# A change to a kernel

A Trainium2 kernel in raw Bass. Each change is traced through the code before it is run; then its result is given, and at the end why.

## The inputs

From the reference program:

~~~python
D_MODEL = 1024
BATCH = 1
SEQ = 256
DEPTH = 1
N_MIXERS = 2
ATT_HEADS = 8
ATT_HEAD_DIM = D_MODEL // ATT_HEADS
MOBA_BLOCK = 256
MOBA_TOPK = 3
MOBA_QUERY_CHUNK = 32
MLSTM_HEADS = 8
MLSTM_DV = D_MODEL // MLSTM_HEADS
MLSTM_DQK = MLSTM_DV // 2
MLSTM_CHUNK = 64
GATE_SOFTCAP = 15.0
D_FF = 4 * D_MODEL
RMS_EPS = 1e-6
N_ATTN_LAYERS = (DEPTH + N_MIXERS - 1) // N_MIXERS
N_MLSTM_LAYERS = DEPTH // N_MIXERS
DEPTH_2 = 2
N_A_LAYERS = DEPTH_2 // 2
N_B_LAYERS = DEPTH_2 - N_A_LAYERS
HGRN_EXPAND = 128
HGRN_HEADS = D_MODEL // HGRN_EXPAND
HGRN_DK = HGRN_EXPAND
HGRN_DV = D_MODEL // HGRN_HEADS
HGRN_D_KEY = HGRN_HEADS * HGRN_DK
HGRN_D_VAL = HGRN_HEADS * HGRN_DV
HGRN_CHUNK = 64
NSA_HEADS = 16
NSA_KV_HEADS = 4
NSA_GROUP = NSA_HEADS // NSA_KV_HEADS
NSA_HEAD_DIM = D_MODEL // NSA_HEADS
NSA_Q_WIDTH = NSA_HEADS * NSA_HEAD_DIM
N_BRANCH = 3
CMP_BLOCK = 32
CMP_STRIDE = 16
CMP_HIDDEN = 256
SEL_BLOCK = 64
N_SELECT = 16
WINDOW = 512
Q_BLOCK = 128
ROPE_THETA = 10000.0
def setup_inputs(seed=0):
    out = dict(first_inputs(seed))
    for name, value in second_inputs(seed + 1).items():
        if name != "x":
            out[name + "_2"] = value
    return out
def setup_inputs(seed=0):
    import zlib
    import numpy as np
    out = dict(_drawn_inputs(seed))
    spreads = {}
    factors = {'ada_b_2': 3.36,
     'norm_mix_2': 8.0,
     'norm_ffn_2': 8.0,
     'hgrn_out_norm_2': 8.0,
     'kv_ada_b_2': 8.0,
     'kv_norm_2': 28.311,
     'nsa_k_norm_2': 28.271,
     'cmp_pos_2': 34.426,
     'nsa_q_norm_2': 28.24}
    for name, (base, spread) in spreads.items():
        noise = np.random.default_rng([zlib.crc32(name.encode()), seed]).standard_normal(out[name].shape)
        drawn = base * np.exp(spread * noise) if base else spread * noise
        out[name] = __import__('jax').numpy.asarray(drawn.astype(out[name].dtype))
    for name, factor in factors.items():
        out[name] = (out[name] * factor).astype(out[name].dtype)
    return out
~~~

## The kernel

This version passes the check below. Parts that the changes do not touch are left out, as marked.

~~~python
from contextlib import ExitStack
import numpy as np
import concourse.bass as bass
from concourse import mybir
F32 = mybir.dt.float32
F32R = mybir.dt.float32r
BF16 = mybir.dt.bfloat16
ALU = mybir.AluOpType
ACT = mybir.ActivationFunctionType
AX = mybir.AxisListType.X
P = 128
T = 256
TT = T // P
D = 1024
KD = D // P
H1, DH1 = 8, 128
FF1 = 4 * D
HH, DK = 8, 128
LEVELS = [64, 32, 16, 8, 4, 2, 1]
NL = len(LEVELS)
HIN_ORDER = (1, 0, 3, 2)
NH, NKV, NG, DN = 16, 4, 4, 64
FFN = -(-8 * D // (3 * 256)) * 256
CB, CS = 32, 16
NCMP = T // CS - CB // CS + 1
# ... lines 26 to 28 left out
N_QKV, N_ACC, N_FF1, N_HIN, N_FF2, N_KV, N_Q = 3, 1, FF1 // 512, 4, FFN // 256, 2, 1
# ... lines 30 to 32 left out
Q_HIN = Q_FF1 + N_FF1
Q_HOUT = Q_HIN + N_HIN
# ... lines 35 to 41 left out
G_HIN = 2 * N_QKV
G_KV = G_HIN + 2 * N_HIN
# ... lines 44 to 51 left out
A_HIN = A_FF1 + N_FF1 - 1
A_HOUT = A_HIN + N_HIN
# ... lines 54 to 58 left out
def constants():
    t = np.arange(P)
    ident = np.eye(P, dtype=np.float32)
# ... lines 62 to 67 left out
    for i, m in enumerate(LEVELS):
        mid = x // (2 * m) * (2 * m) + m
        second = x >= mid
# ... lines 71 to 103 left out
def build(nc, a, out):
    with ExitStack() as ctx:
        def sb(name, shape, dt=F32):
            return ctx.enter_context(nc.sbuf_tensor(name, shape, dt))
        def sem(name):
            return ctx.enter_context(nc.semaphore(name))
# ... lines 110 to 112 left out
        adaw = sb("adaw", [P, 2, 2048])
        adaacc = sb("adaacc", [P, 512])
        xhi = sb("xhi", [P, KD, T], F32R)
        xlo = sb("xlo", [P, KD, T], F32R)
        hhi = sb("hhi", [P, 4, T], F32R)
        hlo = sb("hlo", [P, 4, T], F32R)
# ... lines 119 to 132 left out
        onb = sb("onb", [P, DK])
# ... lines 134 to 138 left out
        psum = ctx.enter_context(nc.psum_tensor("psum", [P, 8, 512], F32))
# ... lines 140 to 142 left out
        ident = cst("ident")
        def area(lo, *shape):
            n = int(np.prod(shape))
            v = arena[:, lo:lo + n]
            if len(shape) == 1:
                return v
            names = "abcde"[:len(shape)]
            return v.rearrange(f"p ({' '.join(names)}) -> p {' '.join(names)}", **{k: s for k, s in zip(names, shape)})
# ... lines 151 to 167 left out
        hin = area(0, 4, TT, D)
        hk = area(8192, TT, D)
        lev = area(10240, LEV_W)
        ML = lev[:, 0:(NL + 2) * P].rearrange("p (l t) -> p l t", t=P)
        MK = lev[:, (NL + 2) * P:LEV_W].bitcast(mybir.dt.uint32).rearrange("p (l t) -> p l t", t=P // 2)
        identm = ident.bitcast(mybir.dt.uint32)
        spare = adaw[:].rearrange("p j n -> p (j n)")
        def levels(x, n):
            return x.rearrange("p (l t) -> p l t", l=n)
        ee = [area(11776, NL + 1, P), area(12800, NL + 1, P)]
        qe = [[area(13824, NL, P), area(14720, NL, P)], [levels(spare[:, 1024 * j:1024 * j + 1024], NL + 1) for j in range(2)]]
        ke = [levels(spare[:, 2048 + 768 * j:2816 + 768 * j], NL - 1) for j in range(2)]
        qkTh = [area(15616, 2, T), adaacc[:].rearrange("p (j t) -> p j t", j=2)]
        am = [area(16128, 3, P), gain_b[:, 0:384].rearrange("p (j t) -> p j t", j=3)]
        ke7 = [gain_b[:, 384:512], gain_b[:, 768:896]]
# ... lines 183 to 189 stand in the diff
        nqT = area(5120, 8, T)
        nkT = area(7168, 2, NKV, T)
        nqrT = area(9216, 8, T)
        nt1 = area(11264, 2048)
        kt2 = area(11264, 2, NKV, P)
        fl = area(5120, 2, CB // 2, NCMP, NKV)
        pT2 = area(5120, 2, 384)
# ... lines 197 to 214 left out
        raw_full = [sem(f"raw_full{s}") for s in range(4)]
        hi_ready = [sem(f"hi_ready{s}") for s in range(4)]
        lo_ready = [sem(f"lo_ready{s}") for s in range(4)]
        used = [sem(f"used{s}") for s in range(4)]
        ada_full = [sem(f"ada_full{s}") for s in range(2)]
        ada_used = [sem(f"ada_used{s}") for s in range(2)]
        ada_step, ada_turned, ada_saved = sem("ada_step"), sem("ada_turned"), sem("ada_saved")
        consts_in, x_in, vec_in = sem("consts_in"), [sem(f"x_in{i}") for i in range(TT)], sem("vec_in")
        vec_turned, vec_saved, c_ready, ones_set = sem("vec_turned"), sem("vec_saved"), sem("c_ready"), sem("ones_set")
        gain_in = sem("gain_in")
        n_sq, n_rstd, n_y, n_turned, n_affine, n_hi, n_x = [sem("n_" + s) for s in ("sq", "rstd", "y", "turned", "affine", "hi", "x")]
        aff_ready = sem("aff_ready")
        p_sq, p_rstd, p_res = [sem("p_" + s) for s in ("sq", "rstd", "res")]
        evac_a, evac_d = sem("evac_a"), sem("evac_d")
        acc_done = sem("acc_done")
        act_done, gate_done, h_turned, h_sq, h_hi, h_lo = [sem(s) for s in ("act_done", "gate_done", "h_turned", "h_sq", "h_hi", "h_lo")]
        bg_turned, bg_saved = sem("bg_turned"), sem("bg_saved")
        a_qk, a_qks, a_s, a_m, a_e, a_pt, a_pts, a_o, a_os = [sem("a_" + s) for s in ("qk", "qks", "s", "m", "e", "pt", "pts", "o", "os")]
        t_turned, t_hi, t_x = sem("t_turned"), sem("t_hi"), sem("t_x")
        lev_in, onb_in, dist_in, bias_ready = sem("lev_in"), sem("onb_in"), sem("dist_in"), sem("bias_ready")
# ... lines 235 to 241 stand in the diff
        dve, actc, poolc = sem("dve_chain"), sem("act_chain"), sem("pool_chain")
        k_ = {n: sem("k_" + n) for n in ("even", "evens", "wgh", "wgl", "flat", "hid", "hidst", "hidT", "hids", "kc", "kcs", "sq", "rs", "kcd", "kct", "kcts",
                                         "vb", "vbs", "krope", "kT", "kTs", "g", "gs", "qsq", "qn", "qT", "qTs", "qr", "qrT", "qrTs",
                                         "cs", "cm", "ce", "cp", "cT", "cTs", "co", "cos")}
        w_s, w_m, w_e, w_pt, w_pts, w_o, w_os = [sem("w_" + s) for s in ("s", "m", "e", "pt", "pts", "o", "os")]
        out_done = sem("out_done")
        def wait(eng, s, v):
            if not isinstance(v, int) or v > 0:
                eng.wait_ge(s, v)
# ... lines 251 to 259 left out
        def _(sp):
            def free_slot(s, n):
                if isinstance(n, int) and n == Q_CMP + 1:
                    sp.wait_ge(used[s], n)
                elif not isinstance(n, int) or n > 0:
                    wait(sp, hi_ready[s], n)
                    wait(sp, lo_ready[s], n)
            def wide(w, s, n, nb, width=512):
# ... lines 268 to 270 left out
                sp.dma_start(dst, v[:, :, bass.ds(nb * width, width)]).then_inc(raw_full[s], 32)
            def deep(w, s, n, g, kt=2):
# ... lines 273 to 275 left out
                sp.dma_start(dst, v[:, bass.ds(g * kt, kt), :]).then_inc(raw_full[s], 32)
            def gated(w, s, n, fb):
# ... lines 278 to 280 left out
                sp.dma_start(dst[:, :, 0:256], v[:, :, bass.ds(fb * 256, 256)]).then_inc(raw_full[s], 16)
                sp.dma_start(dst[:, :, 256:512], v[:, :, bass.ds(fb * 256 + FFN, 256)]).then_inc(raw_full[s], 16)
            def ada(w, half, m, nb):
                if not isinstance(m, int) or m > 0:
                    sp.wait_ge(ada_used[half], m)
                v = w.rearrange("(h kt p) n -> h p kt n", h=2, p=P)[half]
                dst = adaw[:, half, :].rearrange("p (k n) -> p k n", k=4)
                sp.dma_start(dst, v[:, :, bass.ds(nb * 512, 512)]).then_inc(ada_full[half], 16)
# ... lines 289 to 349 left out
            def mlp2(layer, q0, t, ada_a=None, last=False):
                up2, dn2 = a["ffn_w_in_2"][layer], a["ffn_w_out_2"][layer]
                if not last:
                    gated(up2, 0, t + q0 + 1, t + 1)
                if ada_a:
                    ada(ada_a[0], 0, ada_a[1], ada_a[2])
                    ada(ada_a[0], 1, ada_a[1], ada_a[2])
                if not last:
                    gated(up2, 1, t + q0 + 1, t + 1)
                deep(dn2, 2, t + q0, 2 * t, kt=1)
# ... lines 360 to 366 stand in the diff
            f2a = A_F2A - 1
            for t in (1, 2):
                mlp2(0, Q_F2A, t, (a["ada_w_2"][2], t + f2a, t + f2a - M_L2))
            with sp.Fori(M_KV - f2a, M_L3 - f2a) as t:
                mlp2(0, Q_F2A, t, (a["kv_ada_w_2"], t + f2a, t - (M_KV - f2a)))
            with sp.Fori(M_L3 - f2a, N_FF2 - 1) as t:
                mlp2(0, Q_F2A, t, (a["ada_w_2"][3], t + f2a, t - (M_L3 - f2a)))
# ... lines 374 to 400 left out
            for i in range(TT):
                sp.wait_ge(p_res, 11 + i)
                sp.dma_start(out[0].rearrange("(i p) d -> p i d", p=P)[:, i, :], res[:, i, :]).then_inc(out_done, 16)
            sp.wait_ge(out_done, 32)
        @block.gpsimd
        def _(pool):
            gp = nc.gpsimd
            chain = Chain(pool, poolc)
# ... lines 409 to 444 left out
            for n in range(2 * HH):
# ... lines 446 to 451 left out
                kT = qkTh[h % 2][:, 1, i * P:(i + 1) * P]
# ... lines 453 to 463 left out
            with nc.allow_non_contiguous_dma(reason="small operands"):
# ... lines 465 to 467 left out
                gp.dma_start(wgs, a["nsa_w_q_2"][0].rearrange("(k p) n -> p k n", p=P)[:, :, D:D + 48]).then_inc(nsa_in, 16)
# ... lines 469 to 477 left out
        def _(act):
            sc = nc.scalar
            chain = Chain(act, actc)
            def split(s, n, width=2048):
                act.wait_ge(raw_full[s], 32 * n + 32)
                if not isinstance(n, int) or n > 0:
                    act.wait_ge(used[s], n)
                sc.copy(whi[:, s, 0:width], raw[:, s, 0:width]).then_inc(hi_ready[s], 1)
# ... lines 486 to 490 left out
            def norm_high(k):
                for b in range(4):
                    act.wait_ge(n_affine, 4 * k + b + 1)
                    sc.copy(xhi[:, 2 * b:2 * b + 2, :], xf[:, 2 * b:2 * b + 2, :]).then_inc(n_hi, 1)
            def post(k):
                for i in range(TT):
                    if i == 0:
                        act.wait_ge(acc_done, k + 1)
                    else:
# ... lines 500 to 509 stand in the diff
            for i in range(TT):
                act.wait_ge(x_in[i], 16)
                sc.activation(y[:, i, :], res[:, i, :], ACT.Square, accum_out=ss[:, i:i + 1]).then_inc(n_sq, 1)
            act.wait_ge(vec_turned, 1)
            sc.copy(vcol[:], psum[:, 0, 0:96]).then_inc(vec_saved, 1)
            sc.copy(bcol[:], psum[:, 0, 128:128 + 112]).then_inc(vec_saved, 1)
# ... lines 516 to 534 left out
            for h in range(H1 + 1):
                if h < H1:
# ... lines 537 to 540 left out
                    sc.copy(qkT[:, h % 2, T:2 * T], psum[:, h % 2, T:2 * T]).then_inc(a_qks, 1)
# ... lines 542 to 557 left out
            def mlp1(t, first=False):
                split(0, t + (Q_FF1 + 1))
                act.wait_ge(used[1], t + (Q_FF1 + 1))
# ... lines 561 to 565 left out
                for b in range(2):
# ... lines 567 to 570 left out
                    sc.copy(hhi[:, 2 * b:2 * b + 2, :], sq[:, 2 * b:2 * b + 2, :]).then_inc(h_hi, 1)
# ... lines 572 to 581 left out
            def act_of(t):
                sec = HIN_ORDER[t]
                act.wait_ge(evac_d, G_HIN + 2 * t + 2)
                act.wait_ge(evac_a, G_HIN + 2 * t + 2)
                x = hin[:, sec, :, :]
                if sec == 1:
                    chain(sc.activation(tmp, x, ACT.Abs))
                    chain(sc.activation(tmp, tmp, ACT.Exp, scale=-1.0))
                    chain(sc.activation(tmp, tmp, ACT.Ln, bias=1.0))
# ... lines 591 to 621 stand in the diff
                    act.wait_ge(r_z, n - 1)
# ... lines 623 to 630 stand in the diff
                for i in range(TT):
                    ins = sc.activation(hsq[:, i, :], psum[:, 7, (1 + i) * P:(2 + i) * P], ACT.Square,
                                        accum_out=hs[:, 8 * i + h:8 * i + h + 1])
# ... lines 634 to 652 stand in the diff
            split(2, Q_F2A, 1024)
            split(3, Q_F2A, 1024)
            def mlp2(t, q0, hb, first=False, nxt=2048, last=False):
                if not last:
                    split(0, t + (q0 + 1), nxt)
                act.wait_ge(used[1], t + (q0 + 1))
                for i in range(TT):
                    sc.activation(sil[:, i, :], psum[:, 4 + i, 0:256], ACT.Silu).then_inc(act_done, 1)
                if not last:
# ... lines 662 to 665 left out
                sc.copy(hhi[:, 0:2, :], psum[:, 6, :].rearrange("p (k t) -> p k t", k=2)).then_inc(h_hi, 1)
# ... lines 667 to 684 left out
            act.wait_ge(used[3], Q_NQ)
# ... lines 686 to 689 left out
            sc.copy(kt2.rearrange("p j h m -> p j (h m)"), psum[:, 5:7, :]).then_inc(k_["evens"], 1)
# ... lines 691 to 719 left out
            for i in range(TT):
                last = sc.activation(pc[:, i, :, 0:NCMP], pc[:, i, :, 0:NCMP], ACT.Exp)
# ... lines 722 to 748 left out
        def _(v):
            ve = nc.vector
            chain = Chain(v, dve)
            def split(s, n, width=2048):
                v.wait_ge(hi_ready[s], n + 1)
                ve.tensor_tensor(wlo[:, s, 0:width], raw[:, s, 0:width], whi[:, s, 0:width].bitcast(F32),
                                 ALU.subtract).then_inc(lo_ready[s], 1)
            def ada(m, half):
                v.wait_ge(ada_full[half], 16 * m + 16)
                for k in range(4):
                    w = adaw[:, half, k * 512:(k + 1) * 512]
                    c = cact[:, 4 * half + k:4 * half + k + 1]
                    if k:
                        v.wait_ge(ada_step, 6 * m + 3 * half + k)
                    elif half:
                        v.wait_ge(ada_used[0], m + 1)
                    elif not isinstance(m, int) or m > 0:
                        v.wait_ge(ada_turned, m)
                    if half == 0 and k == 0:
                        ins = ve.tensor_scalar(adaacc[:], w, c, None, ALU.mult)
                    else:
                        ins = ve.scalar_tensor_tensor(adaacc[:], w, c, adaacc[:], ALU.mult, ALU.add)
                    ins.then_inc(ada_used[half] if k == 3 else ada_step, 1)
            def ada_save(m, bank=7):
                v.wait_ge(ada_turned, m + 1)
                ve.tensor_copy(adacol[:, bass.ds(m * 4, 4)], psum[:, bank, 0:4]).then_inc(ada_saved, 1)
            def mods(key, gain, upto, n=24):
                c = LCOL[key]
                v.wait_ge(ada_saved, upto)
                v.wait_ge(vec_saved, 2)
                ve.tensor_tensor(adacol[:, c:c + n], adacol[:, c:c + n], bcol[:, c:c + n], ALU.add).then_inc(aff_ready, 1)
# ... lines 780 to 784 left out
            def norm(k, j, shift=True):
                for i in range(TT):
                    v.wait_ge(n_rstd, 2 * j + i + 1)
                    ve.tensor_scalar(y[:, i, :], res[:, i, :], rstd[:, i:i + 1], None, ALU.mult).then_inc(n_y, 1)
# ... lines 789 to 793 left out
            def affine(k, j, b, shift=True):
                v.wait_ge(n_turned, 4 * j + b + 1)
                for q in range(2):
                    kt = 2 * b + q
                    src = psum[:, 4 + b, q * T:(q + 1) * T]
                    if shift:
                        ins = ve.tensor_scalar(xf[:, kt, :], src, gs[:, kt:kt + 1], sh[:, kt:kt + 1], ALU.mult, ALU.add)
                    else:
                        ins = ve.tensor_scalar(xf[:, kt, :], src, gs[:, kt:kt + 1], None, ALU.mult)
                ins.then_inc(n_affine, 1)
            def low(k, b):
# ... lines 805 to 815 stand in the diff
            def residual(k):
                if k < 2:
                    v.wait_ge(gain_in, 16 * k + 16)
                else:
                    v.wait_ge(bg_saved, k - 1)
                for i in range(TT):
                    if i == 0:
                        v.wait_ge(acc_done, k + 1)
                    else:
                        v.wait_ge(used[3], ACC_END[k] + 1)
# ... lines 826 to 832 left out
                    ve.tensor_tensor(res[:, i, :], res[:, i, :], y[:, i, :], ALU.add).then_inc(p_res, 1)
# ... lines 834 to 894 left out
            def mlp1(t, first=False):
# ... lines 896 to 903 left out
                for b in range(2):
                    v.wait_ge(h_hi, 2 * t + b + 1)
                    ve.tensor_tensor(hlo[:, 2 * b:2 * b + 2, :], sq[:, 2 * b:2 * b + 2, :],
                                     hhi[:, 2 * b:2 * b + 2, :].bitcast(F32), ALU.subtract).then_inc(h_lo, 1)
                if not first:
                    split(3, t + Q_FF1)
            mlp1(0, True)
            with v.Fori(1, N_FF1) as t:
                mlp1(t)
            split(2, Q_HIN)
            mods(0, VR["mix2"], 6)
            residual(1)
# ... lines 916 to 927 stand in the diff
                        ada(A_HIN + t, 1)
                    elif t < N_HIN - 1:
                        split(3, Q_HIN + t + 1)
                ada_save(A_HIN + t)
                if t == 1:
# ... lines 933 to 969 stand in the diff
                for h in (2 * p, 2 * p + 1):
                    for i in range(TT):
                        o = hin[:, 0, i, h * DK:(h + 1) * DK]
                        ins = ve.scalar_tensor_tensor(o, o, hs[:, 16 + 8 * i + h:17 + 8 * i + h], hin[:, 3, i, h * DK:(h + 1) * DK],
                                                      ALU.mult, ALU.mult)
# ... lines 975 to 993 stand in the diff
            split(0, Q_F2A)
            split(1, Q_F2A)
            ada_save(A_HOUT)
            gate_save(0)
            residual(2)
            gate_save(1)
# ... lines 1000 to 1002 left out
            def mlp2(t, q0, hb, gb, m=None, first=False, nxt=2048, last=False):
# ... lines 1004 to 1007 left out
                for i in range(TT):
                    v.wait_ge(act_done, 2 * t + (gb + 16 + i + 1))
                    ve.tensor_tensor(gat[:, i, :], sil[:, i, :], psum[:, 4 + i, 256:512], ALU.mult).then_inc(gate_done, 1)
# ... lines 1011 to 1019 left out
                ve.tensor_tensor(hlo[:, 0:2, :], psum[:, 6, :].rearrange("p (k t) -> p k t", k=2),
                                 hhi[:, 0:2, :].bitcast(F32), ALU.subtract).then_inc(h_lo, 1)
# ... lines 1022 to 1214 left out
        def _(pe):
            te = nc.tensor
            def mm(dst, lhsT, rhs, start=True, stop=True, open_=False):
                return te.matmul(dst, lhsT, rhs, start=start, stop=stop, skip_group_check=open_)
            def three(dst, lhi, llo, s, c0, n, start, stop, open_=False):
                wh, wl = whi[:, s, c0:c0 + n], wlo[:, s, c0:c0 + n]
                mm(dst, lhi, wh, start, False, open_)
                mm(dst, lhi, wl, False, False, open_)
                return mm(dst, llo, wh, False, stop, open_)
            def norm(j, ada_upto=0, gates=0):
                wait(pe, ada_saved, ada_upto)
                wait(pe, bg_saved, gates)
                for i in range(TT):
                    pe.wait_ge(n_y, 2 * j + i + 1)
                    for kt in range(KD):
                        b, q = kt // 2, kt % 2
# ... lines 1231 to 1248 stand in the diff
                        pe.wait_ge(evac_d, g + p - 1)
                    for half in range(2):
                        s = 2 * p + half
                        item_ready(s, n)
                        if fresh is not None and p == 0:
                            pe.wait_ge(n_x, 4 * fresh + 2 * half + 2)
                        for i in range(TT):
                            for k in range(4):
                                kt = 4 * half + k
# ... lines 1258 to 1264 stand in the diff
                    for i in range(TT):
                        for f in range(2):
                            for k in range(2):
                                kt = 2 * s + k
                                ins = three(psum[:, 2 * i + f, :], xhi[:, kt, i * P:(i + 1) * P], xlo[:, kt, i * P:(i + 1) * P],
                                            s, k * D + f * 512, 512, kt == 0, kt == KD - 1)
# ... lines 1271 to 1277 stand in the diff
            def ada(m, bank=7):
                pe.wait_ge(ada_used[1], m + 1)
                for c in range(4):
                    ins = mm(psum[:, bank, c:c + 1], adaacc[:, c * P:(c + 1) * P], ones[:])
                ins.then_inc(ada_turned, 1)
            def gate(key, k, bank=4):
                pe.wait_ge(aff_ready, ("order", 0, 1, 2, "kv", 3).index(key))
                wait(pe, bg_saved, k)
                for kt in range(KD):
# ... lines 1287 to 1295 left out
            te.transpose(psum[:, 0, 128:240], vrow2[0:112, :], ident[0:112, 0:112]).then_inc(vec_turned, 1)
# ... lines 1297 to 1301 left out
            with pe.Fori(1, N_QKV) as t:
                project(t + Q_QKV, 2 * t)
                pe.wait_ge(ada_saved, t + A_QKV)
                ada(t + A_QKV)
            pe.wait_ge(bias_ready, 1)
            pe.wait_ge(evac_a, G_HIN)
            pe.wait_ge(evac_d, G_HIN)
# ... lines 1309 to 1348 left out
            def up(n, fresh=None):
                for s in range(2):
                    item_ready(s, n)
                    if fresh is not None:
                        pe.wait_ge(n_x, 4 * fresh + 2 * s + 2)
                    for i in range(TT):
                        for k in range(4):
                            kt = 4 * s + k
                            ins = three(psum[:, 4 + i, :], xhi[:, kt, i * P:(i + 1) * P], xlo[:, kt, i * P:(i + 1) * P],
                                        s, k * 512, 512, kt == 0, kt == KD - 1)
                    ins.then_inc(used[s], 1)
            def down(n, kts, last=False, slots=(2, 3)):
                for s in slots:
                    item_ready(s, n)
                    for i in range(TT):
                        for f in range(2):
                            for k in range(kts):
                                kt = kts * (s - 2) + k
# ... lines 1367 to 1370 left out
                    ins.then_inc(used[s], 1)
            def hidden1(t):
                pe.wait_ge(act_done, 2 * t + 2)
                for b in range(2):
                    if b == 1:
                        pe.wait_ge(ada_saved, t + A_FF1)
                    for q in range(2):
                        for i in range(TT):
                            kt = 2 * b + q
# ... lines 1380 to 1384 left out
            with pe.Fori(1, N_FF1) as t:
                up(t + Q_FF1)
                pe.wait_ge(h_lo, 2 * t)
                down(t + (Q_FF1 - 1), 2, slots=(2,))
                ada(t + (A_FF1 - 1))
                down(t + (Q_FF1 - 1), 2, slots=(3,))
                hidden1(t)
# ... lines 1392 to 1424 stand in the diff
                h, i = n // 2, n % 2
# ... lines 1426 to 1470 stand in the diff
                pe.wait_ge(gate_done, 2 * t + (gb + 2))
                for q in range(2):
                    for i in range(TT):
                        ins = te.transpose(psum[:, 6, q * T + i * P:q * T + (i + 1) * P], gat[:, i, q * P:(q + 1) * P], ident)
                ins.then_inc(h_turned, 1)
            def mlp2(q0, hb, gb, fresh, m0=None):
                open_acc()
                up(q0, fresh)
                mlp2_hidden(0, gb)
                with pe.Fori(1, N_FF2) as t:
                    up(t + q0)
                    pe.wait_ge(h_lo, t + hb)
                    down(t + (q0 - 1), 1)
                    if m0 is not None:
                        pe.wait_ge(ada_saved, t + m0)
                        ada(t + m0)
                    mlp2_hidden(t, gb)
                pe.wait_ge(h_lo, hb + N_FF2)
# ... lines 1489 to 1491 left out
            for t in range(N_KV):
                project(Q_KV + t, G_KV + 2 * t, 384, fresh=None if t else 4)
                wait(pe, ada_saved, A_KV + t)
                ada(A_KV + t)
            pe.wait_ge(evac_a, G_KV + 3)
            pe.wait_ge(evac_d, G_KV + 3)
# ... lines 1498 to 1588 left out
            for w in range(2 * NH + 2):
                if w < 2 * NH:
# ... lines 1591 to 1595 left out
                    kT = nkT[r:r + 64, b, hq // NG, :]
# ... lines 1597 to 1643 left out
~~~

## The check

Each version is built for the chip and then run in the instruction-level simulator with its race detector on. The run must end, and the outputs must be finite and agree with the reference within bounds. A version can fail by a data race, a semaphore race, a deadlock, NaN or inf, wrong values, a read of memory that it has not written, or a refusal by the build. The simulator fills memory that was never written with NaN and refuses most reads of bytes that still belong to an earlier tile.

## Change 1, to the kernel above

~~~diff
--- before.py
+++ after.py
@@ -183,7 +183,10 @@
         ghi, glo = [x[:].rearrange("p k t -> p (k t)").rearrange("p (i n) -> p i n", i=TT) for x in (xhi, xlo)]
         MLr = hhi[:].rearrange("p k t -> p (k t)")
         MLx = hlo[:, 0, 0:P]
+        g0hi, g0lo = [hlo[:, j, :].rearrange("p (i d) -> p i d", i=TT) for j in (2, 3)]
         hs = area(16512, 64)
+        dg = hs[:, 48:64].rearrange("p (i h) -> p i h", i=TT)
+        qk = area(14464, D)
         hsq = gain_b[:, 512:512 + 2 * DK].rearrange("p (i d) -> p i d", i=TT)
         kv = area(0, TT, 6, NKV, DN)
         nq = area(3072, TT, NH, DN)
@@ -235,7 +238,7 @@
         g_d, g_f = sem("g_d"), sem("g_f")
         r_qk, r_qks, r_e, r_ee, r_z, r_k, r_s, r_am, r_o, r_os = [
             sem("r_" + s) for s in ("qk", "qks", "e", "ee", "z", "k", "s", "am", "o", "os")]
-        r_k7 = sem("r_k7")
+        r_k7, r_c, r_cs = sem("r_k7"), sem("r_c"), sem("r_cs")
         g_hi, g_lo, ml_ready, am_clear = sem("g_hi"), sem("g_lo"), sem("ml_ready"), sem("am_clear")
         r_ms, r_rs, r_n = sem("r_ms"), sem("r_rs"), sem("r_n")
         nsa_in, knb_in = sem("nsa_in"), sem("knb_in")
@@ -360,7 +363,7 @@
                 deep(dn2, 3, t + q0, 2 * t + 1, kt=1)
             gated(a["ffn_w_in_2"][0], 0, Q_F2A, 0)
             gated(a["ffn_w_in_2"][0], 1, Q_F2A, 0)
-            sp.wait_ge(r_am, HH)
+            sp.wait_ge(r_c, HH)
             for half in range(2):
                 ada_block(A_HOUT, half)
             mlp2(0, Q_F2A, 0)
@@ -500,10 +503,12 @@
                         act.wait_ge(used[3], ACC_END[k] + 1)
                     sc.activation(y[:, i, :], psum[:, 2 * i:2 * i + 2, :].rearrange("p b n -> p (b n)"), ACT.Square,
                                   accum_out=stat[:, 36 + i:37 + i]).then_inc(p_sq, 1)
+            def turn_high(k, b):
+                act.wait_ge(t_turned, 4 * k + b + 1)
+                sc.copy(xhi[:, 2 * b:2 * b + 2, :], psum[:, 4 + b, :].rearrange("p (k t) -> p k t", k=2)).then_inc(t_hi, 1)
             def turn(k):
                 for b in range(4):
-                    act.wait_ge(t_turned, 4 * k + b + 1)
-                    sc.copy(xhi[:, 2 * b:2 * b + 2, :], psum[:, 4 + b, :].rearrange("p (k t) -> p k t", k=2)).then_inc(t_hi, 1)
+                    turn_high(k, b)
             def evac(n, p, dst):
                 act.wait_ge(used[2 * p + 1], n + 1)
                 sc.copy(dst, psum[:, 2 * p, 0:dst.shape[-1]]).then_inc(evac_a, 1)
@@ -591,31 +596,11 @@
                     sc.activation(hk, x, ACT.Sigmoid, scale=-1.0).then_inc(g_f, 1)
                 elif sec != 2:
                     sc.activation(x, x, ACT.Silu).then_inc(g_f, 1)
-            for t, sec in enumerate(HIN_ORDER):
-                last = t == N_HIN - 1
-                for p in range(2):
-                    split(2 * p, Q_HIN + t + 1)
-                    evac(Q_HIN + t, p, hin[:, sec, 0, p * 512:(p + 1) * 512])
-                    if not (last and p):
-                        split(2 * p + 1, Q_HIN + t + 1)
-                    if p == 0 and t:
-                        act_of(t - 1)
-                if t == 0:
-                    act.wait_ge(lev_in, 16)
-                    act.wait_ge(h_lo, 2 * N_FF1)
-                    act.wait_ge(used[3], Q_HIN)
-                    sc.copy(MLr, ML[:, 0:NL + 1, :].rearrange("p l t -> p (l t)"))
-                    sc.copy(MLx, ML[:, NL + 1, :]).then_inc(ml_ready, 1)
-            act.wait_ge(g_d, 1)
-            act.wait_ge(used[3], Q_HOUT)
-            act.wait_ge(ada_turned, A_HOUT)
-            for b in range(4):
-                sc.copy(ghi[:, :, b * 256:(b + 1) * 256], hin[:, 1, :, b * 256:(b + 1) * 256]).then_inc(g_hi, 1)
             def qk_save(h):
                 act.wait_ge(r_qk, h + 1)
                 if h >= 2:
                     act.wait_ge(r_s, 2 * h - 2)
-                sc.copy(qkTh[h % 2].rearrange("p j t -> p (j t)"), psum[:, 0, :]).then_inc(r_qks, 1)
+                sc.copy(qkTh[h % 2].rearrange("p j t -> p (j t)"), psum[:, 6, :]).then_inc(r_qks, 1)
             def exps(n):
                 act.wait_ge(r_e, n + 1)
                 if n >= 2:
@@ -623,8 +608,38 @@
                     act.wait_ge(r_k, n - 1)
                     if n % 2 == 0:
                         act.wait_ge(r_k7, n // 2)
-                b = 1 + 2 * (n % 2)
+                b = 4 - 4 * (n % 2)
                 sc.activation(ee[n % 2], psum[:, b:b + 2, :].rearrange("p b (l t) -> p (b l) t", t=P), ACT.Exp).then_inc(r_ee, 1)
+            for t, sec in enumerate(HIN_ORDER):
+                last = t == N_HIN - 1
+                for p in range(2):
+                    if not (last and p):
+                        split(2 * p, Q_HIN + t + 1)
+                    evac(Q_HIN + t, p, hin[:, sec, 0, p * 512:(p + 1) * 512])
+                    if not (last and p):
+                        split(2 * p + 1, Q_HIN + t + 1)
+                    if p == 0 and t:
+                        act_of(t - 1)
+                    if p == 0 and t == 2:
+                        act.wait_ge(g_d, 1)
+                        sc.copy(g0hi, hin[:, 1, :, 0:DK]).then_inc(g_hi, 1)
+                    if p == 0 and last:
+                        split(2, Q_HOUT)
+                        qk_save(0)
+                        exps(0)
+                if t == 0:
+                    act.wait_ge(lev_in, 16)
+                    act.wait_ge(h_lo, 2 * N_FF1)
+                    act.wait_ge(used[3], Q_HIN)
+                    sc.copy(MLr, ML[:, 0:NL + 1, :].rearrange("p l t -> p (l t)"))
+                    sc.copy(MLx, ML[:, NL + 1, :]).then_inc(ml_ready, 1)
+            act.wait_ge(used[3], Q_HOUT)
+            def gates_high(b):
+                sc.copy(ghi[:, :, b * 256:(b + 1) * 256], hin[:, 1, :, b * 256:(b + 1) * 256]).then_inc(g_hi, 1)
+            def cross_save(h):
+                act.wait_ge(r_c, h + 1)
+                wait(act, r_o, h)
+                sc.copy(am[h % 2][:, 2, :], psum[:, 7, 0:P]).then_inc(r_cs, 1)
             def out_save(h):
                 act.wait_ge(r_o, h + 1)
                 wait(act, r_ms, h)
@@ -634,19 +649,29 @@
                 ins.then_inc(r_ms, 1)
                 sc.copy(hin[:, 0, :, h * DK:(h + 1) * DK],
                         psum[:, 7, P:3 * P].rearrange("p (i d) -> p i d", i=2)).then_inc(r_os, 1)
-            qk_save(0)
-            exps(0)
+            gates_high(0)
             exps(1)
-            split(3, Q_HOUT)
+            gates_high(1)
+            act.wait_ge(ada_turned, A_HOUT)
+            act.wait_ge(am_clear, 1)
             for h in range(HH):
                 if h + 1 < HH:
                     exps(2 * h + 2)
                     qk_save(h + 1)
                     exps(2 * h + 3)
-                if h:
+                else:
+                    turn_high(1, 0)
+                    turn_high(1, 1)
+                cross_save(h)
+                if h == 0:
+                    gates_high(2)
+                    gates_high(3)
+                else:
                     out_save(h - 1)
             out_save(HH - 1)
-            turn(1)
+            split(3, Q_HOUT)
+            turn_high(1, 2)
+            turn_high(1, 3)
             split(0, Q_F2A)
             split(1, Q_F2A)
             norm(3, 3)
@@ -805,11 +830,13 @@
                 v.wait_ge(n_hi, 4 * k + b + 1)
                 ve.tensor_tensor(xlo[:, 2 * b:2 * b + 2, :], xf[:, 2 * b:2 * b + 2, :],
                                  xhi[:, 2 * b:2 * b + 2, :].bitcast(F32), ALU.subtract).then_inc(n_x, 1)
+            def turn_low(k, b):
+                v.wait_ge(t_hi, 4 * k + b + 1)
+                ve.tensor_tensor(xlo[:, 2 * b:2 * b + 2, :], psum[:, 4 + b, :].rearrange("p (k t) -> p k t", k=2),
+                                 xhi[:, 2 * b:2 * b + 2, :].bitcast(F32), ALU.subtract).then_inc(t_x, 1)
             def turn(k):
                 for b in range(4):
-                    v.wait_ge(t_hi, 4 * k + b + 1)
-                    ve.tensor_tensor(xlo[:, 2 * b:2 * b + 2, :], psum[:, 4 + b, :].rearrange("p (k t) -> p k t", k=2),
-                                     xhi[:, 2 * b:2 * b + 2, :].bitcast(F32), ALU.subtract).then_inc(t_x, 1)
+                    turn_low(k, b)
             def evac(n, p, dst):
                 v.wait_ge(used[2 * p + 1], n + 1)
                 ve.tensor_copy(dst, psum[:, 2 * p + 1, 0:dst.shape[-1]]).then_inc(evac_d, 1)
@@ -916,12 +943,27 @@
             norm(2, 2)
             split(3, Q_HIN)
             tmp = area(12416, TT, D)
-            hg = hin[:, 3, :, :].rearrange("p i (h d) -> p (i h) d", d=DK)
+            def q_part(n):
+                h, i = n // 2, n % 2
+                if i == 0:
+                    v.wait_ge(r_qks, h + 1)
+                v.wait_ge(r_ee, n + 1)
+                if n >= 4:
+                    v.wait_ge(r_s, n - 3)
+                w = NL + i
+                ve.tensor_tensor(qe[i][h % 2][:, 0:w, :], ee[i][:, 0:w, :], psum[:, 6, i * P:(i + 1) * P].unsqueeze(1)
+                                 .to_broadcast([P, w, P]), ALU.mult).then_inc(r_z, 1)
             for t, sec in enumerate(HIN_ORDER):
                 for p in range(2):
                     split(2 * p, Q_HIN + t + 1)
                     if p == 0:
                         ada(A_HIN + t, 0)
+                    elif t == N_HIN - 1:
+                        v.wait_ge(g_f, 2)
+                        for i in range(TT):
+                            chain(ve.tensor_tensor(qk, hin[:, 0, i, :], hk[:, i, :], ALU.mult))
+                            chain(ve.tensor_reduce(dg[:, i, :], qk.rearrange("p (h d) -> p h d", d=DK), AX, ALU.add))
+                        q_part(0)
                     evac(Q_HIN + t, p, hin[:, sec, 1, p * 512:(p + 1) * 512])
                     if p == 0:
                         split(1, Q_HIN + t + 1)
@@ -933,37 +975,31 @@
                     v.wait_ge(g_f, 1)
                     ve.scalar_tensor_tensor(hin[:, 1, :, :].rearrange("p i n -> p (i n)"), hin[:, 1, :, :].rearrange("p i n -> p (i n)"),
                                             0.0, tmp.rearrange("p i n -> p (i n)"), ALU.min, ALU.subtract).then_inc(g_d, 1)
-            for b in range(4):
-                v.wait_ge(g_hi, b + 1)
+                elif t == 2:
+                    v.wait_ge(g_hi, 1)
+                    ve.tensor_tensor(g0lo, hin[:, 1, :, 0:DK], g0hi.bitcast(F32), ALU.subtract).then_inc(g_lo, 1)
+            def gates_low(b):
+                v.wait_ge(g_hi, b + 2)
                 ve.tensor_tensor(glo[:, :, b * 256:(b + 1) * 256], hin[:, 1, :, b * 256:(b + 1) * 256],
                                  ghi[:, :, b * 256:(b + 1) * 256].bitcast(F32), ALU.subtract).then_inc(g_lo, 1)
-            v.wait_ge(g_f, 3)
-            v.wait_ge(onb_in, 16)
-            chain(ve.tensor_tensor(hg, hg, onb[:].unsqueeze(1).to_broadcast([P, 2 * HH, DK]), ALU.mult))
-            def q_part(n):
-                h, i = n // 2, n % 2
-                if i == 0:
-                    v.wait_ge(r_qks, h + 1)
-                v.wait_ge(r_ee, n + 1)
-                if n >= 4:
-                    v.wait_ge(r_s, n - 3)
-                w = NL + i
-                ve.tensor_tensor(qe[i][h % 2][:, 0:w, :], ee[i][:, 0:w, :], psum[:, 0, i * P:(i + 1) * P].unsqueeze(1)
-                                 .to_broadcast([P, w, P]), ALU.mult).then_inc(r_z, 1)
+            def gains(h0):
+                for i in range(TT):
+                    x = hin[:, 3, i, h0 * DK:(h0 + 4) * DK].rearrange("p (h d) -> p h d", d=DK)
+                    ins = ve.tensor_tensor(x, x, onb[:].unsqueeze(1).to_broadcast([P, 4, DK]), ALU.mult)
+                chain(ins)
             def second(x, m):
                 return x.rearrange("p i (j s r) -> p i j s r", s=2, r=m)[:, :, :, 1, :]
             def pick(h):
-                x, s5 = am[h % 2][:, 0:2, :], psum[:, 5:7, :]
+                x, s2 = am[h % 2][:, 0:2, :], psum[:, 2:4, :]
                 v.wait_ge(r_s, 2 * h + 2)
                 wait(v, r_o, h - 1)
-                chain(ve.tensor_copy(x[0:64, :, 64:128], s5[0:64, :, 0:64]))
+                chain(ve.tensor_copy(x[0:64, :, 64:128], s2[0:64, :, 0:64]))
                 for l, m in enumerate(LEVELS[1:]):
-                    src = s5[:, :, 64 + 64 * l:128 + 64 * l] if m > 1 else \
-                        psum[:, 7, 384:512].rearrange("p (i t) -> p i t", i=2)
+                    src = s2[:, :, 64 + 64 * l:128 + 64 * l].rearrange("p i (j r) -> p i j r", r=m)
                     chain(ve.copy_predicated(second(x, m), MK[:, l, :].rearrange("p (j r) -> p j r", r=m).unsqueeze(1)
-                                             .to_broadcast([P, 2, 64 // m, m]), src.rearrange("p i (j r) -> p i j r", r=m)))
-                ve.copy_predicated(x, identm.unsqueeze(1).to_broadcast([P, 2, P]), s5[:, :, 384:512])
-                ve.tensor_copy(am[h % 2][:, 2, :], psum[:, 7, 0:P]).then_inc(r_am, 1)
+                                             .to_broadcast([P, 2, 64 // m, m]), src))
+                ve.copy_predicated(x, identm.unsqueeze(1).to_broadcast([P, 2, P]),
+                                   dg[:, :, h].unsqueeze(2).to_broadcast([P, 2, P])).then_inc(r_am, 1)
             def normed(p):
                 v.wait_ge(r_rs, p + 1)
                 v.wait_ge(r_os, 2 * p + 2)
@@ -975,19 +1011,31 @@
                 ins.then_inc(r_n, 1)
             v.wait_ge(ada_used[0], A_HOUT)
             v.wait_ge(ada_used[1], A_HOUT)
-            q_part(0)
+            gates_low(0)
             q_part(1)
-            split(3, Q_HOUT)
+            gates_low(1)
             v.wait_ge(am_clear, 1)
+            v.wait_ge(g_f, 3)
+            v.wait_ge(onb_in, 16)
             for h in range(HH):
                 if h + 1 < HH:
                     q_part(2 * h + 2)
                     q_part(2 * h + 3)
+                else:
+                    gains(4)
+                    turn_low(1, 0)
+                    turn_low(1, 1)
                 pick(h)
+                if h == 0:
+                    gates_low(2)
+                    gates_low(3)
+                    gains(0)
                 if h % 2 and h > 1:
                     normed((h - 3) // 2)
+            turn_low(1, 2)
+            split(3, Q_HOUT)
             normed(HH // 2 - 1)
-            turn(1)
+            turn_low(1, 3)
             mods(1, VR["ffn2"], 12)
             ada(A_HOUT, 0)
             ada(A_HOUT, 1)
@@ -1231,18 +1279,18 @@
                         ins = te.transpose(psum[:, 4 + b, q * T + i * P:q * T + (i + 1) * P], y[:, i, kt * P:(kt + 1) * P], ident)
                         if i == TT - 1 and q == 1:
                             ins.then_inc(n_turned, 1)
-            def turn(k, x, ready=None):
+            def turn_part(b, x):
+                for q in range(2):
+                    for i in range(TT):
+                        kt = 2 * b + q
+                        ins = te.transpose(psum[:, 4 + b, q * T + i * P:q * T + (i + 1) * P], x[:, i, kt * P:(kt + 1) * P], ident)
+                ins.then_inc(t_turned, 1)
+            def turn(k, x):
                 for b in range(4):
-                    if ready is not None:
-                        pe.wait_ge(ready, b + 1)
-                    for q in range(2):
-                        for i in range(TT):
-                            kt = 2 * b + q
-                            ins = te.transpose(psum[:, 4 + b, q * T + i * P:q * T + (i + 1) * P], x[:, i, kt * P:(kt + 1) * P], ident)
-                    ins.then_inc(t_turned, 1)
+                    turn_part(b, x)
             def item_ready(s, n):
                 pe.wait_ge(lo_ready[s], n + 1)
-            def project(n, g, width=512, fresh=None):
+            def project(n, g, width=512, fresh=None, between=None):
                 for p in range(2):
                     if not isinstance(g, int) or g >= 2:
                         pe.wait_ge(evac_a, g + p - 1)
@@ -1258,7 +1306,9 @@
                                 ins = three(psum[:, 2 * p + i, 0:width], xhi[:, kt, i * P:(i + 1) * P], xlo[:, kt, i * P:(i + 1) * P],
                                             s, k * width, width, kt == 0, kt == KD - 1)
                         ins.then_inc(used[s], 1)
-            def accumulate(n, turned, m=None, gated=None):
+                    if p == 0 and between is not None:
+                        between()
+            def accumulate(n, turned, m=None, gated=None, late=None):
                 for s in range(4):
                     item_ready(s, n)
                     pe.wait_ge(t_x, 4 * turned + s + 1)
@@ -1271,7 +1321,10 @@
                         if s == 3 and i == 0:
                             ins.then_inc(acc_done, 1)
                     ins.then_inc(used[s], 1)
+                    if s < 2 and late is not None:
+                        late(s + 2)
                     if s == 2 and m is not None:
+                        pe.wait_ge(t_x, 4 * turned + 4)
                         ada(m)
                     if s == 2 and gated is not None:
                         gate(gated, 0)
@@ -1392,33 +1445,41 @@
             pe.wait_ge(h_lo, 2 * N_FF1)
             down(Q_FF1 + N_FF1 - 1, 2, last=True)
             norm(2, ada_upto=A_HIN)
-            for t in range(N_HIN):
-                project(Q_HIN + t, G_HIN + 2 * t, fresh=None if t else 2)
-                wait(pe, ada_saved, A_HIN + t)
-                ada(A_HIN + t)
-            pe.wait_ge(evac_a, G_KV)
-            pe.wait_ge(evac_d, G_KV)
-            pe.wait_ge(g_f, 2)
             def heads_qk(h):
                 if h:
                     pe.wait_ge(r_qks, h)
                     pe.wait_ge(r_z, 2 * h)
                 for j, src in enumerate((hin[:, 0], hk)):
                     for i in range(TT):
-                        ins = te.transpose(psum[:, 0, j * T + i * P:j * T + (i + 1) * P], src[:, i, h * DK:(h + 1) * DK], ident)
+                        ins = te.transpose(psum[:, 6, j * T + i * P:j * T + (i + 1) * P], src[:, i, h * DK:(h + 1) * DK], ident)
                 ins.then_inc(r_qk, 1)
             def exponents(n):
                 h, i = n // 2, n % 2
                 if i == 0:
-                    pe.wait_ge(g_lo, h // 2 + 1)
+                    pe.wait_ge(g_lo, h // 2 + 2 if h else 1)
                 if n >= 2:
                     pe.wait_ge(r_ee, n - 1)
                 parts = [(0, MLr[:, 0:512]), (512, MLr[:, 512:1024])] if i == 0 else [(0, MLr[:, 0:512]), (512, MLr[:, 512:896]), (896, MLx)]
-                e = psum[:, 1 + 2 * i:3 + 2 * i, :].rearrange("p b n -> p (b n)")
+                e = psum[:, 4 - 4 * i:6 - 4 * i, :].rearrange("p b n -> p (b n)")
                 for c0, m in parts:
-                    for x in (ghi, glo):
-                        ins = mm(e[:, c0:c0 + m.shape[-1]], x[:, i, h * DK:(h + 1) * DK], m, x is ghi, x is glo)
+                    for j in range(2):
+                        x = (ghi, glo)[j][:, i, h * DK:(h + 1) * DK] if h else (g0hi, g0lo)[j][:, i, :]
+                        ins = mm(e[:, c0:c0 + m.shape[-1]], x, m, j == 0, j == 1)
                 ins.then_inc(r_e, 1)
+            def first_head():
+                pe.wait_ge(g_f, 2)
+                heads_qk(0)
+                pe.wait_ge(ml_ready, 1)
+                exponents(0)
+            for t in range(N_HIN):
+                project(Q_HIN + t, G_HIN + 2 * t, fresh=None if t else 2, between=first_head if t == N_HIN - 1 else None)
+                wait(pe, ada_saved, A_HIN + t)
+                ada(A_HIN + t)
+            pe.wait_ge(evac_a, G_KV - 1)
+            pe.wait_ge(evac_d, G_KV - 1)
+            exponents(1)
+            pe.wait_ge(evac_a, G_KV)
+            pe.wait_ge(evac_d, G_KV)
             def second(x, m):
                 return x.rearrange("p (j s r) -> p j s r", s=2, r=m)[:, :, 1, :]
             def scores(n):
@@ -1426,45 +1487,46 @@
                 pe.wait_ge(r_z, n + 1)
                 pe.wait_ge(r_k, n + 1)
                 wait(pe, r_am, h)
-                qT, kT = [qkTh[h % 2][:, j, i * P:(i + 1) * P] for j in range(2)]
-                for l, m in enumerate(LEVELS[:-1]):
+                kT = qkTh[h % 2][:, 1, i * P:(i + 1) * P]
+                for l, m in enumerate(LEVELS):
                     for z in range(2 if l else 1):
-                        mm(psum[64 * z:64 * z + 64, 5 + i, 64 * l:64 * l + 64], ke[i][:, l, 64 * z:64 * z + 64],
-                           second(qe[i][h % 2][:, l, :], m))
-                for z in range(2):
-                    ins = mm(psum[64 * z:64 * z + 64, 5 + i, 384:512], kT[:, 64 * z:64 * z + 64], qT)
-                if i == 1:
-                    wait(pe, r_os, h)
-                    for i2 in range(TT):
-                        for z in range(2):
-                            mm(psum[64 * z:64 * z + 64, 7, 384 + 64 * i2:448 + 64 * i2],
-                               qkTh[h % 2][:, 1, i2 * P + 64 * z:i2 * P + 64 * z + 64], second(qe[i2][h % 2][:, NL - 1, :], 1))
-                    pe.wait_ge(r_k7, h + 1)
-                    ins = mm(psum[:, 7, 0:P], ke7[h % 2], qe[1][h % 2][:, NL, :])
+                        ins = mm(psum[64 * z:64 * z + 64, 2 + i, 64 * l:64 * l + 64], (ke[i][:, l, :] if m > 1 else kT)[:, 64 * z:64 * z + 64],
+                                 second(qe[i][h % 2][:, l, :], m))
                 ins.then_inc(r_s, 1)
+            def cross(h):
+                pe.wait_ge(r_k7, h + 1)
+                wait(pe, r_cs, h)
+                wait(pe, r_os, h - 1)
+                mm(psum[:, 7, 0:P], ke7[h % 2], qe[1][h % 2][:, NL, :]).then_inc(r_c, 1)
             def outputs(h):
                 pe.wait_ge(r_am, h + 1)
+                pe.wait_ge(r_cs, h + 1)
+                wait(pe, r_os, h)
                 x, c = am[h % 2], slice(h * DK, (h + 1) * DK)
                 mm(psum[:, 7, P:2 * P], x[:, 0, :], hin[:, 2, 0, c])
                 mm(psum[:, 7, 2 * P:3 * P], x[:, 1, :], hin[:, 2, 1, c], True, False)
                 mm(psum[:, 7, 2 * P:3 * P], x[:, 2, :], hin[:, 2, 0, c], False, True).then_inc(r_o, 1)
-            heads_qk(0)
-            pe.wait_ge(ml_ready, 1)
-            exponents(0)
-            exponents(1)
             pe.wait_ge(ada_saved, A_HOUT)
             for h in range(HH):
                 if h + 1 < HH:
                     exponents(2 * h + 2)
                     exponents(2 * h + 3)
                     heads_qk(h + 1)
+                else:
+                    pe.wait_ge(r_ee, 2 * HH)
+                    for b in range(2):
+                        pe.wait_ge(r_n, b + 1)
+                        turn_part(b, hin[:, 0, :, :])
+                scores(2 * h)
+                scores(2 * h + 1)
+                cross(h)
                 if h:
                     outputs(h - 1)
-                scores(2 * h)
-                scores(2 * h + 1)
             outputs(HH - 1)
-            turn(1, hin[:, 0, :, :], r_n)
-            accumulate(Q_HOUT, 1, A_HOUT, 0)
+            def late_turn(b):
+                pe.wait_ge(r_n, b + 1)
+                turn_part(b, hin[:, 0, :, :])
+            accumulate(Q_HOUT, 1, A_HOUT, 0, late_turn)
             gate(1, 1)
             norm(3, gates=2)
             def mlp2_hidden(t, gb):
~~~

### Trace

1. Hunks in order.
 - Names: `g0hi`/`g0lo` (hlo rows 2 and 3), `dg` (hs columns 48:64), `qk` (arena 14464..15488), semaphores `r_c`, `r_cs`.
 - SP: `ada_block` waits `r_c` instead of `r_am`.
 - ACT: `turn_high` is split out. `qk_save` reads bank 6, `exps` banks 4,5 or 0,1. Head 0 starts inside t=3. `cross_save` is new, and the `ada_turned` wait and `split(3, Q_HOUT)` move.
 - DVE: `turn_low`, `q_part(0)` and `dg` in t=3, `gates_low` waiting b+2, split `gains`, and a `pick` on banks 2,3 without the cross copy.
 - PE: `turn_part`, `between`, `late`; qk to bank 6, exponents to 4,5/0,1, scores to 2,3, cross alone in bank 7; outputs after cross.

2. PSUM during t=3. `project` p=0 writes banks 0,1 and p=1 banks 2,3. `first_head` between them writes bank 6 and banks 4,5. norm(2)'s use of 4..7 ended before project p=0 finished, by `pe.wait_ge(n_x, 4 * fresh + 2 * half + 2)` with value 12. `exponents(1)` writes banks 0,1 after both evacs reach G_KV-1, which is exactly t=3, p=0 (G_HIN+7). Scores write 2,3 after G_KV. No conflict.

3. Does t=3 deadlock? ACT's `split(2, Q_HOUT)` needs used[2] = Q_HOUT, so PE must reach p=1, s=2. PE in between needs g_f 2 (`act_of(1)` at t=2), ml_ready (t=0) and g_lo 1 (DVE end of t=2). None needs ACT's t=3. PE p=1 needs evacs at G_HIN+6, from t=2. Then used[2] rises and ACT goes on to `qk_save(0)` and `exps(0)`. DVE's `q_part(0)` needs r_qks 1 and r_ee 1, both from there. It runs.

4. g_hi/g_lo counts. Head 0 gives 1, `gates_high(b)` gives b+2, `gates_low(b)` waits b+2 and gives g_lo b+2. Exponents wait 1, 2, 3, 3, 4, 4, 5, 5 for h=0..7; head 1 sits in columns 0:256, block 0, value 2. Blocks 2,3 come at h=0 on both engines, after `cross_save(0)` and `pick(0)`. Heads 4 and later need them.

5. `g0hi` bytes: hlo rows 2,3 miss MLx (row 0, 0:128). FF1's readers ended: ACT waited `used[3], Q_HIN` earlier, and DVE's write follows g_hi 1. g0hi's source is final through `act.wait_ge(g_d, 1)`. Full `ghi` overlays xhi and is written after `used[3], Q_HOUT`, the last project read.

6. Arena. `qk` 14464..15488 begins where tmp (12416..14464) ends and overlaps qe[0]. The chained reduce finishes before `q_part(0)` writes 13824..14720. `ee[0]` (11776..12800) overlaps tmp; ACT passed g_d, after tmp's last read. `dg` is read only in `pick`. Whether omitted lines use hs 48:64 cannot be seen; the printed uses are 0..31.

7. Diagonal value: scores put keys on partitions and queries on the free axis, so the element at (p, p) is the per-token sum of q times k. `qk` is hin[:, 0, i] (SiLU done, g_f 2) times hk, reduced over each d; `dg[:, :, h]` is broadcast under `identm`. This replaces the deleted product `kT`, `qT`. hin[:, 0] is overwritten only by later `out_save`. The m=1 level is l=6, columns 384:448, which `pick` reads for l=5 of LEVELS[1:]: 64+320=384. Matches.

8. Does r_s, no longer covering cross, release qe[1] early? `q_part(2h+1)` waits `r_s` 2h-2, incremented before `cross(h-2)`. But it also waits r_ee 2h+2, which needs `exponents(2h+1)`, issued in PE iteration h-1, after `cross(h-2)`. The Trainium skill's TensorE page states that MATMULs complete in program order, so the cross read is over. ke7 reuse after a later r_ee has the same order.

9. Bank 7, h=0: `cross(0)`, `cross_save(0)` (r_c 1, r_o 0). h=1: `cross(1)` waits r_cs 1; `outputs(0)` waits r_am 1, r_cs 1. ACT's `cross_save(1)` waits r_c 2 and r_o 1, so PE's outputs are finished before ACT reads bank 7. The PSUM page makes the same bank × quadrant a hazard even on disjoint columns; `wait(act, r_o, h)` covers that. h=2: `cross(2)` waits r_cs 2, r_os 1. Last: `outputs(7)` waits r_am 8, r_cs 8, r_os 7; `out_save(7)` waits r_o 8. Nothing circular. cross's start flag clears bits only, and each output group is opened and closed without a cross inside it.

10. am slices: `pick(h)` waits r_o h-1, `cross_save` the stronger r_o h; their columns are disjoint, and ACT added `am_clear`. outputs waits for both producers.

11. Early turn at h=7. PE waits r_ee 16, so all exponents have been read from banks 4,5 and from ghi; r_n 1 and 2 come from DVE at h=3 and h=5, needing out_save(3) of iteration 4. `turn_high(1,0)` then writes xhi over ghi[:, 0, 0:512], already dead. `gains(4)` precedes `normed(2)`; `gains(0)` precedes `normed(0)`.

12. Late turn. accumulate s=0 writes banks 0..3 after r_ee 16 and r_am 8. `late(2)` waits r_n 3 (DVE h=7), bank 6, all q_part reads covered by r_z 16. ACT: out_save(7), split(3), turn_high 2, 3; DVE: turn_low 2, split(3), normed(3), turn_low 3. `late(3)` waits r_n 4, behind r_os 8, so bank 7 is free. `ada(m)` waits t_x 8 before writing bank 7. No cycle.

13. SP: r_c 8 is after all scores and the last cross, the last printed readers of qe[1] and ke in adaw. ke7 and am lie elsewhere.

14. Removed order: ACT formerly waited `ada_turned, A_HOUT` before any exps. adaacc as qkTh[1] is first written by `qk_save(1)`, still behind that wait. DVE keeps its `ada_used` waits before `q_part(1)`. Pool's ke[0] lies in adaw half 1 and can now start while DVE's `ada(A_HIN + 3, 1)` reads. The printed ACT and PE lines no longer order these two; Pool's own waits are in omitted lines, so this is undecided.

15. Operands: each DVE op has at most one PSUM input; `dg` and its mask are SBUF from partition 0; fp32r pairs stay together. `v.wait_ge(g_f, 3)` still precedes gains.

16. Weighing: every printed chain closes. The riskiest new access is ACT's read of bank 7 in `cross_save` beside PE's outputs, closed by `wait(act, r_o, h)`. The residual risks are Pool's unseen guard on adaw and the unseen use of hs 48:64. The forecast is a pass.

Verdict before the run: it passes the check (chance of passing: 73 in 100).

### Result

The version passed the check. It also gave the right result on a Trainium2 chip.

## Why change 1 passed

A near version failed with a data race:

~~~text
RaceCondition: Single-core race (core 0)
WRITE(adaw) without proper synchronization with prior op READ(adaw) which is PE instruction #2188, but this WRITE is only synchronized with PE instructions through #2187. The current op is SDMA packets on HWDGE queue of SP (qSPDynamicHW) engines 0,1,2,3,4,5,6,7,8,9,10,11,12,13,14,15 (#116 on engine 0).
Prior Instruction I-5586 :  PE Matmult wait:S[r_os]>=6 out=[dt.float32@psum_set+3584:[[4096, 128], [1, 128]]] in=[dt.float32@adaw_set+1920:[[4096, 128], [1, 128]], dt.float32@gain_b_set+768:[[1024, 128], [1, 128]]] start_tensor_calc=True stop_tensor_calc=True tile_size=(128, 128) tile_position=(0, 0)  update:S[r_c]++1
[cut]
~~~

From that version to this one:

~~~diff
--- before.py
+++ after.py
@@ -364,5 +364,5 @@
             gated(a["ffn_w_in_2"][0], 0, Q_F2A, 0)
             gated(a["ffn_w_in_2"][0], 1, Q_F2A, 0)
-            sp.wait_ge(r_am, HH)
+            sp.wait_ge(r_c, HH)
             for half in range(2):
                 ada_block(A_HOUT, half)
~~~

The place easiest to break was SP's reload of `adaw`. `qe[1]` lies in `spare`, a view of `adaw`. `cross(7)` reads `qe[1][1][:, NL, :]`, which starts at 1024 + 7 × 128 = 1920, in half 0. Before the change this matmul stood inside `scores`, before `ins.then_inc(r_s, 1)`. `pick` waits `r_s` 2h+2 before it raises `r_am`, so `sp.wait_ge(r_am, HH)` covered it.

The change moves the matmul into `cross`, issued after the increment of `r_s`. From then on `r_am` 8 proves only that `scores(15)` is finished. The matmul's own completion raises `r_c`, so `sp.wait_ge(r_c, HH)` covers it. It covers the earlier scores too, because the Trainium skill's TensorE page says MATMULs complete in program order.

The near version kept `r_am`, and its message names the pair. The earlier read is the matmul at `adaw_set+1920` with `wait:S[r_os]>=6` and `update:S[r_c]++1`, which is `cross(7)`. The later access is a DMA on SP's queue, ordered only through PE #2187, one before #2188; #2187 is likely the last matmul of `scores(15)`. The rule, that a buffer's overwrite must be ordered after all its earlier reads, comes from the code and the message.

The trace in hindsight. The forecast was right. Step 13 decided it: "r_c 8 is after all scores and the last cross" is the guard that the near version lacks. Step 16 ranked `cross_save` in bank 7 as riskiest instead; its closure by `wait(act, r_o, h)` holds.

One false step, harmless: step 7, "overwritten only by later `out_save`". `normed` also writes `hin[:, 0]`, through `ve.scalar_tensor_tensor(o, o, ...)`; both come after the products for `dg`.

Step 8's remark on ke7 reuse, step 6's doubt on hs 48:64 and step 14's doubt on Pool's ke[0] rest on left-out lines. The pass shows no detected race or wrong value from them in the simulator; the correct chip result is separate evidence, and the guarding lines remain unseen.

To carry over. When a matmul is moved past the semaphore increment that used to cover it, check each wait that releases its operands' memory, including a DMA wait on another queue that relied on that increment through a third engine.
